# A change to a kernel

A Trainium2 kernel in raw Bass for eight cores. Each change is traced through the code before it is run; then its result is given, and at the end why.

## The inputs

From the reference program:

~~~python
D_MODEL = 1024
BATCH = 1
SEQ = 1024
DEPTH = 2
N_MIXERS = 4
HEAD_DIM = 64
N_HEADS = D_MODEL // HEAD_DIM
D_FF = 4 * D_MODEL
Q_BLOCK = 128
ROPE_THETA = 500000.0
ROT_DIM = HEAD_DIM // 4
RMS_EPS = 1e-6
NEG_INF = -1e30
FORCE_SCORE = 1e9
POOL_WINDOWS = (2, 4, 8, 16)
POOL_GROUP = D_MODEL // len(POOL_WINDOWS)
CONV_WIDTH = 3
NSA_KV_HEADS = 4
NSA_GROUP = N_HEADS // NSA_KV_HEADS
CMP_BLOCK = 32
CMP_STRIDE = 16
SLC_BLOCK = 64
SLC_TOPK = 16
WIN = 512
CMP_HIDDEN = 256
kernel_name = "hybrid_fox_pool_conv_nsa_trunk"
~~~

The reference program's inputs, by name, type and shape, before any split over the cores:

~~~text
x: float32 [1, 1024, 1024]
positions: int32 [1024]
l0_norm_mix: float32 [1024]
l0_fox_w_qkv: float32 [1024, 3072]
l0_fox_w_f: float32 [1024, 16]
l0_fox_b_f: float32 [16]
l0_fox_w_o: float32 [1024, 1024]
l0_norm_mlp: float32 [1024]
l0_mlp_w1: float32 [1024, 4096]
l0_mlp_w2: float32 [4096, 1024]
l1_norm_mix: float32 [1024]
l1_pool_w: float32 [4, 256, 256]
l1_pool_scale: float32 [1024]
l1_norm_mlp: float32 [1024]
l1_mlp_w1: float32 [1024, 4096]
l1_mlp_w2: float32 [4096, 1024]
l2_norm_mix: float32 [1024]
l2_conv_w_in: float32 [1024, 3072]
l2_conv_w: float32 [3, 1024]
l2_conv_w_out: float32 [1024, 1024]
l2_norm_mlp: float32 [1024]
l2_mlp_w1: float32 [1024, 4096]
l2_mlp_w2: float32 [4096, 1024]
l3_norm_mix: float32 [1024]
l3_nsa_w_in: float32 [1024, 2608]
l3_nsa_cmp_pe_k: float32 [32, 64]
l3_nsa_cmp_w1_k: float32 [2048, 256]
l3_nsa_cmp_w2_k: float32 [256, 64]
l3_nsa_cmp_pe_v: float32 [32, 64]
l3_nsa_cmp_w1_v: float32 [2048, 256]
l3_nsa_cmp_w2_v: float32 [256, 64]
l3_nsa_w_o: float32 [1024, 1024]
l3_norm_mlp: float32 [1024]
l3_mlp_w1: float32 [1024, 4096]
l3_mlp_w2: float32 [4096, 1024]
final_norm: float32 [1024]
~~~

## The kernel

This version passes the check below. Parts that the changes do not touch are left out, as marked.

~~~python
from contextlib import ExitStack
import itertools
import numpy as np
import concourse.bass as bass
from concourse import mybir
F32 = mybir.dt.float32
F32R = mybir.dt.float32r
ACT = mybir.ActivationFunctionType
ALU = mybir.AluOpType
CORES = 8
T = 1024
D = 1024
P = 128
KD = D // P
HEADS = 16
HD = 64
PAIRS = HEADS // 2
FF = 4096
NF = FF // P
WINDOWS = (2, 4, 8, 16)
HALO = max(WINDOWS)
OWN = T // CORES
QN = OWN + HALO
Q2 = 2 * QN
FIRST_Q = T - QN
NT = T // P
HALF = 512
VQ = 256
VG = VQ + HEADS
V0_ORDER = (4, 5, 6, 7, 0, 1, 2, 3)
X_PIECES = [(0, HALF, HALF + 2 * P), (0, HALF + 2 * P, T), (0, 0, HALF)] + [(k, 0, T) for k in range(1, KD)]
FIRST_PIECES = len(X_PIECES) - KD + 1
SCALE = HD ** -0.5
EPS = 1e-6
NEG = -1e30
KB = 1024
ARENA = 206 * KB
RING_A, RING_B = 4, 16
SQ_BUFS = 3
STAT_BEHIND = 0
SPLIT_AHEAD = 14
STAT_AT = 14
O_EARLY = 2
O_AHEAD = 5
O_LAST = 4
GROUP = HALF // P
STACK = (slice(0, HALO), slice(32, 32 + HALO), slice(64, 64 + HALO))
STACKED = STACK[2].stop
GROUPS = NF // GROUP
FIRST_GROUPS = 3
KPAIRS = KD // 2
POOL_AT = 6
POOL_EARLY = 1
POOL_BEFORE_STAT = 2
WINDOWS_AHEAD = 4
IDLE_FIRST, IDLE_ROW, IDLE_POOL = 2, 2, 1
FIRST_LIMIT = 8
FIRST_AHEAD = 2
UP1_AHEAD = 15
TAIL_AHEAD = 8
def unit_order():
    order = [("k", 0), ("q", 0)]
    for p in range(PAIRS - 1):
        order += [("q", p + 1), ("k", p + 1)]
        if p in (2, 4):
            order += [("v", p // 2, 0), ("v", p // 2, 1)]
    order += [("v", 3, 0), ("v", 3, 1)]
    order += [("o", j) for j in range(KD)]
    order += [("up0", f) for f in range(NF)]
    for j in range(KD):
        order += [("dn0", j, part) for part in range(NF // KD)]
        if j == POOL_AT:
            order.append(("pool", 0))
    order.append(("pool", 1))
    order += [("up1", c, kk) for kk in range(KPAIRS) for c in range(FIRST_GROUPS)]
    for c in range(FIRST_GROUPS, GROUPS):
        order += [("up1", c, kk) for kk in range(KPAIRS)]
        if c > FIRST_GROUPS:
            order += [("dn1", (c - FIRST_GROUPS - 1) * GROUP + i) for i in range(GROUP)]
    order += [("dn1", f) for f in range((GROUPS - FIRST_GROUPS - 1) * GROUP, NF)]
    return order
UNITS = unit_order()
U = {name: n for n, name in enumerate(UNITS)}
FIRST_B = U["o", 0]
PLAIN = ("o",)
SPLITS = list(itertools.accumulate(int(name[0] not in PLAIN) for name in UNITS))
UP1_ORDER = [name for name in UNITS if name[0] == "up1"]
def build(nc, weights, w_vg, x_t, x_own, b_f, gains, pool_scale, key_cols, mask, tri_in, ident_in, band_in, band_halo_in,
          gain_out, out):
    ctx = ExitStack()
    with ctx:
        def sem(name):
            return ctx.enter_context(nc.semaphore(name))
        base = (nc.sbuf_base + 31) // 32 * 32
        ctx.enter_context(nc.sbuf_tensor("arena", [P, ARENA // 4], F32))
        def at(name, shape, dt, off):
            return nc.alloc_sbuf_tensor_at(name, shape, dt, offset=base + off)
# ... lines 98 to 100 left out
        gain_sb = at("gains", [P, 4 * KD], F32, 3840)
# ... lines 102 to 110 left out
        xr = at("residual", [P, KD * QN], F32, 7 * KB)
        sq_r = at("residual_squares", [P, KD * QN], F32, 7 * KB + 4608)
        GT = NT * HEADS
# ... lines 114 to 117 left out
        XG = 16 * KB
        xg = at("x_gain_parts", [P, 2 * KD * T], F32R, XG)
        VK = 80 * KB
# ... lines 121 to 124 left out
        RA = 112 * KB
        LP = 144 * KB
# ... lines 127 to 132 left out
        OT = 180 * KB
        o_sb = at("attn_out", [P, PAIRS * QN], F32, OT)
        HT = 189 * KB
        q_sb = [at(f"queries{i}", [P, QN], F32, HT + 576 * i) for i in range(2)]
        SC = HT + 4608
# ... lines 138 to 141 left out
        q_half = at("q_half", [P, QN], F32, SC + 8640)
        diag = at("rstd_diagonals", [P, 2 * P], F32, SC)
        idle_in = at("idle_operand", [P, HALF], F32, SC + 1024)
        h_t = at("h_parts", [P, KD * Q2], F32R, HT)
        g_t = at("pool_in_parts", [P, KD * Q2], F32R, OT)
        hid = at("hidden_parts", [P, NF * Q2], F32R, LP)
        z_hi, z_lo = (at(n, [P, D], F32R, HT + 4 * KB * i) for i, n in enumerate(("pool_z_hi", "pool_z_lo")))
        m_t = at("mlp1_in_parts", [P, KD * 2 * OWN], F32R, LP)
        band_hi, band_lo = (at(n, [P, len(WINDOWS) * OWN], F32R, LP + 8 * KB + 2 * KB * i) for i, n in enumerate(
# ... lines 151 to 155 left out
        x_nat = at("x_nat", [P, D], F32, HT)
        y_nat = at("y_nat", [P, D], F32, HT + 4 * KB)
        S2 = 198 * KB
        half_sb = [at(f"half_sb{i}", [P, 2 * QN], F32, S2 + 1152 * i) for i in range(2)]
        act_sb = [at(f"act_sb{i}", [P, 2 * QN], F32, S2 + 2304 + 1152 * i) for i in range(3)]
        both_sb = at("down_halves", [P, 2 * QN], F32, S2)
        z_stack = [at(f"pool_z_halo_parts{g}", [STACKED, 2 * P], F32R, off) for g, off in enumerate(
            (S2 + 1152, S2 + 3200, S2 + 6400, 1536))]
        y_sq = at("y_squares", [P, HALF], F32, S2)
        st_row = at("rstd_own_row", [P, QN], F32, S2 + 5760)
        st_ms = at("own_mean_square", [P, QN], F32, 1536)
        def ring_slot(n, off):
            return (at(f"w_raw{n}", [P, 1024], F32, off), at(f"w_lo{n}", [P, 1024], F32R, off),
                    at(f"w_hi{n}", [P, 1024], F32R, off + 4 * KB))
# ... lines 170 to 174 left out
        slot_q0 = ring_slot("q0", LP + 18432)
        def slot_of(u):
            if u == 1:
                return slot_q0
            return ring_a[(u + RING_A - 1) % RING_A] if u < FIRST_B else ring_b[(u - FIRST_B) % RING_B]
        ps = ctx.enter_context(nc.psum_tensor("acc", [P, 8 * HALF], F32))
        def bank(b, n=HALF):
            return ps[:, b * HALF:b * HALF + n]
# ... lines 183 to 190 left out
        w_hi, w_lo, dn0_used, up1_used, dn1_used = (sem(n) for n in ("w_hi", "w_lo", "dn0_used", "up1_used", "dn1_used"))
# ... lines 192 to 205 left out
        pv_full, o_done = sem("pv_full"), sem("o_done")
        o_full, dn0_full, z_full = sem("o_full"), sem("dn0_full"), sem("z_full")
        x1_step, x2_step, x3_done = sem("x1_step"), sem("x2_step"), sem("x3_done")
        h_hi, h_lo, g_hi, g_lo, m_hi, m_lo = (sem(n) for n in ("h_hi", "h_lo", "g_hi", "g_lo", "m_hi", "m_lo"))
        sq1_step, sq2_done, sq2_added, sq3_done = (sem(n) for n in ("sq1_step", "sq2_done", "sq2_added", "sq3_done"))
        o_stat, dn0_stat, pool_stat = sem("o_stat"), sem("dn0_stat"), sem("pool_stat")
        inv1_step, inv3_step = sem("inv1_step"), sem("inv3_step")
        up_full, up_half, up_sum, up_relu, up_sq, hid_hi, hid_lo = (sem(n) for n in (
            "up_full", "up_half", "up_sum", "up_relu", "up_sq", "hid_hi", "hid_lo"))
        stacks_zeroed = sem("stacks_zeroed")
        z_hi_done, z_lo_done, z_twice_done, band_hi_done, band_lo_done, pooled = (sem(n) for n in (
            "z_hi_done", "z_lo_done", "z_twice_done", "band_hi_done", "band_lo_done", "pooled"))
# ... lines 218 to 229 left out
        PROJ = {name: n for n, name in enumerate(proj)}
        K1_BANK, COL_BANK = 7, 3
        LATER_V_BANKS = (4, 5, 0, 1, 2, 3, 4, 5)
        V_PAIR = {1: 2, 2: 4, 3: PAIRS - 1}
# ... lines 234 to 241 left out
        def proj_bank(n):
            return proj_banks[n]
        PV_BANKS, SUM_BANKS = [6] * (PAIRS - 1) + [4], [6] * (PAIRS - 1) + [5]
        def score_psum(t, half):
            return bank(t // 2 % 2 * 2 + half)[:, t % 2 * QN:(t % 2 + 1) * QN]
        def sum_psum(p):
            return bank(SUM_BANKS[p])[:, QN:Q2]
        O_BANKS, DN0_BANKS = tuple(range(KD)), (6, 7)
        O_STAT_BANK, DN0_STAT_BANKS, POOL_STAT_BANK = 7, (4, 5), 5
        def z_psum(g):
            return bank(g)[:, 0:2 * P], bank(g)[0:HALO, 2 * P:4 * P]
        def pooled_psum(j):
            return bank(4 + j % 4, P)
        BAND_HALVES = [slice(i * 2 * OWN, (i + 1) * 2 * OWN) for i in range(2)]
        SS = VG + 16
        def xr_cols(j, first=0):
            return slice(j * QN + first, (j + 1) * QN)
        def tokens3(a, n, j0, j1, c0, c1):
            return a[:, :].rearrange("p (k n) -> p k n", n=n)[:, j0:j1, c0:c1]
        def up_banks(i):
            v = ps[:, 2 * (i % 3) * HALF:(2 * (i % 3) + 2) * HALF].rearrange("p (b n) -> p b n", n=HALF)
            return v[:, :, 0:QN], v[:, :, QN:Q2]
        def used(u):
            name = UNITS[u]
            what = name[0]
            if what in "vkq":
                last = {"v": ("v", name[1], NT - 1), "k": ("k", name[1], 1), "q": name}[what]
                return proj_full, PROJ[last] + 1
            if what == "o":
                return o_full, name[1] + 1
            if what == "up0":
                return up_full, name[1] // 2 + 1
            if what == "dn0":
                parts = NF // KD - 1
                return (dn0_used, parts * name[1] + name[2] + 1) if name[2] < parts else (dn0_full, name[1] + 1)
            if what == "pool":
                return z_full, 2 * name[1] + 2
            if what == "up1":
                return up1_used, UP1_ORDER.index(name) + 1
            return dn1_used, name[1] + 1
        def split_limits():
# ... lines 283 to 286 left out
            limits["dn0", KD - 1] = limits["dn0", KD - 2]
            for j in range(KD):
                limits["pool", j] = limits["dn0", KD - 1] + max(0, j - WINDOWS_AHEAD + 1)
            for i in range(NF // 2):
                limits["up0", i, 0] = U["up0", 2 * i] + min(5 + i, SPLIT_AHEAD)
                limits["up0", i, 1] = U["up0", 2 * i] + 1 + min(5 + i, SPLIT_AHEAD)
            limits["first"] = U["up1", FIRST_GROUPS - 1, KPAIRS - 1] + FIRST_LIMIT
            limits["up1", FIRST_GROUPS - 1] = limits["first"] + FIRST_AHEAD
            for c in range(FIRST_GROUPS, GROUPS):
# ... lines 296 to 301 left out
        LIMIT = split_limits()
        @block.sync
        def _(sp):
# ... lines 305 to 346 left out
            for u in range(RING_A, len(UNITS)):
                load_unit(u)
                if u == RING_A + 1:
                    sp.wait_ge(ncol_done, 1)
                    sp.dma_start(xr[:, :], x_own).then_inc(xr_s, 16)
                if u == U["up1", FIRST_GROUPS, 0]:
                    sp.wait_ge(dn0_full, KD)
# ... lines 354 to 360 left out
        def _(gp):
            gp.memset(ones[:, :], 1.0).then_inc(consts_ready, 1)
            gp.memset(idle_in[:, :], 1.0).then_inc(idle_ready, 1)
            gp.memset(gate_e[:, 0:HEADS], 0.0).then_inc(e_zeroed, 1)
            for p in range(PAIRS):
                gp.wait_ge(max_step, 3 * p + 3)
                gp.partition_all_reduce(max_all[:, :], max_tmp[p % 2][:, 0:Q2], P, bass.bass_isa.ReduceOp.max).then_inc(max_done, 1)
            n = KD * QN
            gp.wait_ge(x1_step, KD)
            gp.wait_ge(up_full, 4)
            gp.tensor_tensor(sq_r[:, :], xr[:, :], xr[:, :], ALU.mult).then_inc(sq1_step, 1)
            for step in range(3):
                n //= 2
                gp.wait_ge(sq1_step, step + 1)
                gp.tensor_tensor(sq_r[:, 0:n], sq_r[:, 0:n], sq_r[:, n:2 * n], ALU.add).then_inc(sq1_step, 1)
            gp.wait_ge(hid_lo, NF // 2)
            gp.wait_ge(inv1_step, 2)
            for g in range(len(WINDOWS)):
                gp.memset(z_stack[g][:, :].bitcast(F32), 0.0).then_inc(stacks_zeroed, 1)
            for j in range(1, KD - 1):
                if j == 1:
                    gp.wait_ge(sq2_done, 1)
                else:
                    gp.wait_ge(sq2_added, j - 1)
                gp.wait_ge(sq2_done, j + 1)
                gp.tensor_tensor(sq_r[:, 0:QN], sq_r[:, 0:QN], sq_r[:, j * QN:(j + 1) * QN], ALU.add).then_inc(sq2_added, 1)
            gp.wait_ge(dn0_full, KD)
            gp.memset(band_stack[:, :].bitcast(F32), 0.0).then_inc(stacks_zeroed, 1)
        def split_wait(eng, u):
            if u < FIRST_B:
                eng.wait_ge(w_in_a[(u + RING_A - 1) % RING_A], 16 * (u // RING_A + 1))
            else:
                b = u - FIRST_B
                eng.wait_ge(w_in_b[b % RING_B], 16 * (b // RING_B + 1))
        @block.scalar
        def _(act):
            split_at = [0]
            def split_until(n):
                for u in range(split_at[0], min(n, len(UNITS))):
                    split_at[0] = u + 1
                    if UNITS[u][0] in PLAIN:
                        continue
                    raw, _, hi = slot_of(u)
                    split_wait(act, u)
                    act.activation(hi[:, :], raw[:, :], ACT.Copy).then_inc(w_hi, 1)
            def root(i, n, ms, rt):
                act.wait_ge(ms_done, i + 1)
                act.activation(rt[:, 0:n], ms[:, 0:n], ACT.Sqrt).then_inc(rt_done, 1)
            def v_part(q, t):
                n = PROJ["v", q, t]
                act.wait_ge(proj_full, n + 1)
                if q == 0:
                    act.wait_ge(gate_step, 1 if t >= 4 else 2)
                elif t == 0:
                    act.wait_ge(pv_full, 2 * q)
                act.activation(v_sb[:, t * VQ:(t + 1) * VQ], bank(proj_bank(n), VQ), ACT.Copy,
                               scale=rstd_col[:, t:t + 1]).then_inc(v_done, 1)
            def k_part(p, c):
                n = PROJ["k", p, c]
                act.wait_ge(proj_full, n + 1)
                act.activation(k_sb[:, c * HALF:(c + 1) * HALF], bank(proj_bank(n)), ACT.Copy).then_inc(k_done, 1)
            def q_halves(p):
                n = PROJ["q", p]
                act.wait_ge(proj_full, n + 1)
                if p:
                    act.wait_ge(q_step, 2 * p - 1)
                act.activation(q_half[:, :], ps[:, proj_bank(n) * HALF + QN:proj_bank(n) * HALF + Q2], ACT.Copy).then_inc(q_half_done, 1)
# ... lines 428 to 462 left out
            def logits(p, t):
                act.wait_ge(s_full, NT // 2 * p + t // 2 + 1)
                for half in range(2):
                    act.activation(logit[p % 2][:, t * Q2 + half * QN:t * Q2 + (half + 1) * QN], score_psum(t, half), ACT.Identity,
                                   bias=ncol[:, t * HEADS + 2 * p + half:t * HEADS + 2 * p + half + 1],
                                   scale=key_scale[:, t:t + 1]).then_inc(s_used, 1)
            def probs(p, h):
                act.wait_ge(sub_done, 2 * p + h + 1)
                c = slice(h * NT * Q2 // 2, (h + 1) * NT * Q2 // 2)
                act.activation(logit[p % 2][:, c], logit[p % 2][:, c], ACT.Exp).then_inc(exp_done, 1)
# ... lines 473 to 525 left out
            for j in range(KD):
                split_until(LIMIT["o", j])
                act.wait_ge(x1_step, j + 1)
                act.activation(h_t[:, j * Q2:j * Q2 + QN], xr[:, xr_cols(j)], ACT.Copy, scale=gain_sb[:, KD + j:KD + j + 1]).then_inc(h_hi, 1)
            def hid_part(i):
                act.wait_ge(up_sq, i + 1)
                act.activation(tokens3(hid, Q2, 2 * i, 2 * i + 2, 0, QN), act_sb[i % 3][:, :].rearrange("p (b n) -> p b n", n=QN),
                               ACT.Copy).then_inc(hid_hi, 1)
            act.activation(fin[:, 6:7], ones[:, 0:1], ACT.Sqrt).then_inc(consts_ready, 1)
            for i in range(NF // 2):
                a = act_sb[i % 3]
                act.wait_ge(up_full, i + 1)
                if i >= 2:
                    act.wait_ge(up_sum, i - 1)
                act.activation(half_sb[i % 2][:, :].rearrange("p (b n) -> p b n", n=QN), up_banks(i)[1], ACT.Copy).then_inc(up_half, 1)
                if i:
                    hid_part(i - 1)
                split_until(LIMIT["up0", i, 0])
                act.wait_ge(up_sum, i + 1)
                act.activation(a[:, :], a[:, :], ACT.Relu).then_inc(up_relu, 1)
                split_until(LIMIT["up0", i, 1])
                act.wait_ge(up_relu, i + 1)
                act.activation(a[:, :], a[:, :], ACT.Square).then_inc(up_sq, 1)
            hid_part(NF // 2 - 1)
            def z_part(g):
                act.wait_ge(z_full, g + 1)
                act.wait_ge(stacks_zeroed, len(WINDOWS))
                own, halo = z_psum(g)
                act.activation(z_stack[g][STACK[0], :], halo, ACT.Copy).then_inc(z_hi_done, 1)
                act.activation(z_hi[:, g * 2 * P:(g + 1) * 2 * P], own, ACT.Copy).then_inc(z_hi_done, 1)
                act.wait_ge(z_hi_done, 2 * g + 1)
                act.activation(z_stack[g][STACK[2], :], z_stack[g][STACK[0], :].bitcast(F32), ACT.Copy).then_inc(z_twice_done, 1)
            for j in range(KD):
                act.wait_ge(x2_step, 3 * j + 3)
                act.activation(sq_r[:, j * QN:(j + 1) * QN], xr[:, xr_cols(j)], ACT.Square).then_inc(sq2_done, 1)
                act.activation(g_t[:, j * Q2:j * Q2 + QN], xr[:, xr_cols(j)], ACT.Copy,
                               scale=gain_sb[:, 2 * KD + j:2 * KD + j + 1]).then_inc(g_hi, 1)
                if j == POOL_AT:
                    for g in range(POOL_EARLY):
# ... lines 565 to 572 left out
            for c in BAND_HALVES:
                act.activation(band_hi[:, c], band[:, c], ACT.Copy, scale=pool_rstd[:, 0:1]).then_inc(band_hi_done, 1)
                if c.start == 0:
                    act.wait_ge(stacks_zeroed, len(WINDOWS) + 1)
                    for r in STACK[0:2]:
                        act.activation(band_stack[r, :], band_halo[:, :], ACT.Copy, scale=pool_rstd[0:HALO, 1:2]).then_inc(band_hi_done, 1)
            for g in range(POOL_BEFORE_STAT, len(WINDOWS)):
                z_part(g)
            for j in range(KD):
                act.wait_ge(x3_done, j + 1)
                act.activation(m_t[:, j * 2 * OWN:j * 2 * OWN + OWN], xr[:, xr_cols(j, HALO)], ACT.Copy,
                               scale=gain_sb[:, 3 * KD + j:3 * KD + j + 1]).then_inc(m_hi, 1)
                act.activation(sq_r[:, j * OWN:(j + 1) * OWN], xr[:, xr_cols(j, HALO)], ACT.Square).then_inc(sq3_done, 1)
                split_until(LIMIT["pool", j])
            split_until(LIMIT["first"])
            for b in range(2):
                act.wait_ge(nat_full, b + 1)
                act.activation(x_nat[:, b * HALF:(b + 1) * HALF], bank(4 + b), ACT.Copy).then_inc(nat_done, 1)
            def positive(c):
                act.wait_ge(up1_used, UP1_ORDER.index(("up1", c, KPAIRS - 1)) + 1)
                if c >= 3:
                    act.wait_ge(turned, c - 2)
                act.activation(hid_nat[c % 3][:, :], bank(c % 4), ACT.Relu).then_inc(relu1, 1)
                act.wait_ge(relu1, c + 1)
                act.activation(hid_nat[c % 3][:, :], hid_nat[c % 3][:, :], ACT.Square).then_inc(sq1, 1)
            def hid1_part(c):
                act.wait_ge(turned, c + 1)
                if c >= 3:
                    act.wait_ge(dn1_used, GROUP * (c - 2))
                act.activation(tokens3(hid1[c % 3], 2 * OWN, 0, GROUP, 0, OWN), bank(4 + c % 2).rearrange("p (i n) -> p i n", n=OWN),
                               ACT.Copy).then_inc(hid1_hi, 1)
# ... lines 604 to 624 left out
        def _(dve):
            split_at = [0]
            def split_until(n):
                for u in range(split_at[0], min(n, len(UNITS))):
                    split_at[0] = u + 1
                    if UNITS[u][0] in PLAIN:
                        continue
                    raw, lo, hi = slot_of(u)
                    dve.wait_ge(w_hi, SPLITS[u])
                    dve.tensor_tensor(lo[:, :], raw[:, :], hi[:, :].bitcast(F32), ALU.subtract).then_inc(w_lo, 1)
# ... lines 635 to 647 left out
            def q_scaled(p):
                dve.wait_ge(q_half_done, p + 1)
                dve.tensor_tensor(q_sb[p % 2][:, :], bank(proj_bank(PROJ["q", p]), QN), q_half[:, :], ALU.add).then_inc(q_step, 1)
                dve.wait_ge(q_step, 2 * p + 1)
                if p == 0:
                    dve.wait_ge(row_done, 1)
                dve.tensor_tensor(q_sb[p % 2][:, :], q_sb[p % 2][:, :], rstd_row[:, :], ALU.mult).then_inc(q_step, 1)
            def squares_sum(k):
                if k >= 2:
                    dve.wait_ge(sq_added, k - 1)
                dve.wait_ge(sq_done, k + 1)
                dve.tensor_tensor(sq_sum[:, :], (sq_x[0] if k == 1 else sq_sum)[:, :], sq_x[k % SQ_BUFS][:, :], ALU.add).then_inc(sq_added, 1)
# ... lines 660 to 676 left out
            def gate_rows(t0, t1):
                dve.tensor_tensor(g3(gate_z)[:, t0:t1], ps[:, :].rearrange("p (t n) -> p t n", n=HALF)[:, t0:t1, VQ:VG],
                                  rstd_col[:, t0:t1].unsqueeze(2).broadcast_to([P, t1 - t0, HEADS]), ALU.mult).then_inc(gate_step, 1)
# ... lines 680 to 710 left out
            def inverse_sums(p):
                dve.wait_ge(sum_full, p + 1)
                if p:
                    dve.wait_ge(o_done, p)
                dve.reciprocal(row_inv[:, :], sum_psum(p)).then_inc(inv_done, 1)
            def attn_out(p):
                dve.wait_ge(inv_done, p + 1)
                dve.wait_ge(pv_full, p + 1)
                dve.tensor_tensor(o_sb[:, p * QN:(p + 1) * QN], bank(PV_BANKS[p], QN), row_inv[:, :], ALU.mult).then_inc(o_done, 1)
# ... lines 720 to 734 left out
            def shifted(p, h):
                dve.wait_ge(max_done, p + 1)
                v = logit[p % 2][:, :].rearrange("p (t n) -> p t n", n=Q2)[:, h * NT // 2:(h + 1) * NT // 2, :]
                dve.tensor_tensor(v, v, max_all[:, :].unsqueeze(1).broadcast_to([P, NT // 2, Q2]),
                                  ALU.subtract).then_inc(sub_done, 1)
            def sums(p):
                n = NT * Q2
                dve.wait_ge(exp_done, 2 * p + 2)
                if p:
                    dve.wait_ge(sum_full, p)
                for step in range(3):
                    n //= 2
                    if step:
                        dve.wait_ge(sum_step, 3 * p + step)
                    a = logit[p % 2] if step == 0 else sum_tmp
                    dve.tensor_tensor(sum_tmp[:, 0:n], a[:, 0:n], a[:, n:2 * n], ALU.add).then_inc(sum_step, 1)
# ... lines 751 to 788 left out
            for j in range(KD):
                x = xr[:, xr_cols(j)]
                dve.wait_ge(o_full, j + 1)
                dve.tensor_tensor(x, bank(O_BANKS[j], QN), x, ALU.add).then_inc(x1_step, 1)
                split_until(LIMIT["o", j])
                dve.wait_ge(h_hi, j + 1)
                dve.scalar_tensor_tensor(h_t[:, j * Q2 + QN:(j + 1) * Q2], x, gain_sb[:, KD + j:KD + j + 1],
                                         h_t[:, j * Q2:j * Q2 + QN].bitcast(F32), ALU.mult, ALU.subtract).then_inc(h_lo, 1)
            def hid_part(i):
                dve.wait_ge(hid_hi, i + 1)
                dve.tensor_tensor(tokens3(hid, Q2, 2 * i, 2 * i + 2, QN, Q2), act_sb[i % 3][:, :].rearrange("p (b n) -> p b n", n=QN),
                                  tokens3(hid, Q2, 2 * i, 2 * i + 2, 0, QN).bitcast(F32), ALU.subtract).then_inc(hid_lo, 1)
            for i in range(NF // 2):
                dve.wait_ge(up_half, i + 1)
                if i >= 3:
                    dve.wait_ge(hid_lo, i - 2)
                dve.tensor_tensor(act_sb[i % 3][:, :].rearrange("p (b n) -> p b n", n=QN), up_banks(i)[0],
                                  half_sb[i % 2][:, :].rearrange("p (b n) -> p b n", n=QN), ALU.add).then_inc(up_sum, 1)
                split_until(LIMIT["up0", i, 0])
                if i:
                    hid_part(i - 1)
                split_until(LIMIT["up0", i, 1])
                if i == STAT_AT // 2 + 2:
                    dve.wait_ge(o_stat, 1)
                    dve.tensor_scalar(st_ms[:, :], bank(O_STAT_BANK, QN), 1.0 / D, EPS, ALU.mult, ALU.add).then_inc(inv1_step, 1)
                    dve.wait_ge(inv1_step, 1)
                    dve.reciprocal(st_row[:, :], st_ms[:, :]).then_inc(inv1_step, 1)
            hid_part(NF // 2 - 1)
            def z_part(g):
                own, halo = z_psum(g)
                c = slice(g * 2 * P, (g + 1) * 2 * P)
                dve.wait_ge(z_hi_done, 2 * g + 2)
                dve.tensor_tensor(z_lo[:, c], own, z_hi[:, c].bitcast(F32), ALU.subtract).then_inc(z_lo_done, 1)
                dve.tensor_tensor(z_stack[g][STACK[1], :], halo, z_stack[g][STACK[0], :].bitcast(F32), ALU.subtract).then_inc(z_lo_done, 1)
            dve.wait_ge(inv1_step, 2)
            for j in range(KD):
                x = xr[:, xr_cols(j)]
                dve.wait_ge(dn0_full, j + 1)
                dve.tensor_tensor(both_sb[:, :].rearrange("p (b n) -> p b n", n=QN),
                                  bank(DN0_BANKS[j % 2], Q2).rearrange("p (b n) -> p b n", n=QN),
                                  st_row[:, :].unsqueeze(1).broadcast_to([P, 2, QN]), ALU.mult).then_inc(x2_step, 1)
                for half in range(2):
                    dve.wait_ge(x2_step, 3 * j + 1 + half)
                    dve.tensor_tensor(x, both_sb[:, half * QN:(half + 1) * QN], x, ALU.add).then_inc(x2_step, 1)
                dve.wait_ge(g_hi, j + 1)
                dve.scalar_tensor_tensor(g_t[:, j * Q2 + QN:(j + 1) * Q2], x, gain_sb[:, 2 * KD + j:2 * KD + j + 1],
                                         g_t[:, j * Q2:j * Q2 + QN].bitcast(F32), ALU.mult, ALU.subtract).then_inc(g_lo, 1)
                if j == POOL_AT:
                    for g in range(POOL_EARLY):
# ... lines 838 to 842 left out
            for i, c in enumerate(BAND_HALVES):
                dve.wait_ge(band_hi_done, 1 if i == 0 else 4)
                dve.scalar_tensor_tensor(band_lo[:, c], band[:, c], pool_rstd[:, 0:1], band_hi[:, c].bitcast(F32), ALU.mult,
                                         ALU.subtract).then_inc(band_lo_done, 1)
                if i == 0:
                    dve.wait_ge(band_hi_done, 2)
                    dve.scalar_tensor_tensor(band_stack[STACK[2], :], band_halo[:, :], pool_rstd[0:HALO, 1:2],
                                             band_stack[STACK[0], :].bitcast(F32), ALU.mult, ALU.subtract).then_inc(band_lo_done, 1)
            def m_part(j):
                dve.wait_ge(m_hi, j + 1)
                dve.scalar_tensor_tensor(m_t[:, j * 2 * OWN + OWN:(j + 1) * 2 * OWN], xr[:, xr_cols(j, HALO)],
                                         gain_sb[:, 3 * KD + j:3 * KD + j + 1], m_t[:, j * 2 * OWN:j * 2 * OWN + OWN].bitcast(F32),
                                         ALU.mult, ALU.subtract).then_inc(m_lo, 1)
            dve.wait_ge(pscale_s, 16)
            for j in range(KD):
                x = xr[:, xr_cols(j, HALO)]
                dve.wait_ge(pooled, j + 1)
                dve.scalar_tensor_tensor(x, pooled_psum(j), pscale_sb[:, j:j + 1], x, ALU.mult, ALU.add).then_inc(x3_done, 1)
                if POOL_EARLY + j + 1 < len(WINDOWS):
                    z_part(POOL_EARLY + j + 1)
# ... lines 863 to 866 left out
            def hid1_part(c):
                dve.wait_ge(hid1_hi, c + 1)
                h = hid1[c % 3]
                dve.tensor_tensor(tokens3(h, 2 * OWN, 0, GROUP, OWN, 2 * OWN), bank(4 + c % 2).rearrange("p (i n) -> p i n", n=OWN),
                                  tokens3(h, 2 * OWN, 0, GROUP, 0, OWN).bitcast(F32), ALU.subtract).then_inc(hid1_lo, 1)
# ... lines 872 to 910 left out
        def _(pe):
            xg_hi_t = lambda k, c0, n: xg[:, k * T + c0:k * T + c0 + n]
            xg_lo_t = lambda k, c0, n: xg[:, (KD + k) * T + c0:(KD + k) * T + c0 + n]
            def bank_free(n):
                if proj_bank(n) < 4:
                    pe.wait_ge(s_used, 2 * NT * (V_PAIR[proj[n][1]] + 1) - 4 * (proj_bank(n) < 2))
                    return
                name = proj[max(m for m in range(n) if proj_bank(m) == proj_bank(n))]
                pe.wait_ge(*{"v": lambda: (v_done, NT * name[1] + (V0_ORDER.index(name[2]) if name[1] == 0 else name[2]) + 1),
                             "k": lambda: (k_done, 2 * name[1] + name[2] + 1),
                             "q": lambda: (q_step, 2 * name[1] + 1)}[name[0]]())
# ... lines 922 to 936 left out
            def values(q, t):
                for k in range(KD):
                    value_step(q, t, k)
# ... lines 940 to 953 left out
            def keys(p, c):
                for k in range(KD):
                    key_step(p, c, k)
# ... lines 957 to 973 left out
            def sums(p):
                pe.wait_ge(sum_step, 3 * p + 3)
                if SUM_BANKS[p] in PV_BANKS[:p]:
                    pe.wait_ge(o_done, p)
                if p == PAIRS - 1:
                    pe.wait_ge(v_done, NT * (PAIRS // 2))
                for half in range(2):
                    mm = pe.matmul(sum_psum(p)[half * HD:(half + 1) * HD, :], ones[:, 0:HD], sum_tmp[:, half * QN:(half + 1) * QN],
                                   start=True, stop=True)
                mm.then_inc(sum_full, 1)
# ... lines 984 to 1006 left out
            def weighted_values(p):
# ... lines 1008 to 1012 left out
                for t in range(NT):
                    pe.wait_ge(v_done, NT * (p // 2) + t + 1 if p > 1 else NT)
                    if t % 4 == 0:
                        pe.wait_ge(exp_done, 2 * p + t // 4 + 1)
                    for half in range(2):
                        c, q = t * VQ + p % 2 * P + half * HD, t * Q2 + half * QN
                        mm = pe.matmul(out_v[half * HD:(half + 1) * HD, :], v_sb[:, c:c + HD], logit[p % 2][:, q:q + QN],
                                       start=(t == 0), stop=(t == NT - 1))
                mm.then_inc(pv_full, 1)
            def token_step(dst, w, lo, hi, src, k, first, last):
                wide = lambda: pe.matmul(dst[:, 0:Q2], hi[:, w], src[:, k * Q2:(k + 1) * Q2], start=first, stop=last)
                if first:
                    wide()
                mm = pe.matmul(dst[:, 0:QN], lo[:, w], src[:, k * Q2:k * Q2 + QN], start=False, stop=False)
                return mm if first else wide()
            def idle(b, n, src):
                for _ in range(n):
                    pe.matmul(bank(b), ones[:, :], src[:, :], start=True, stop=True)
# ... lines 1031 to 1034 left out
                def first_row(tiles):
                    pe.wait_ge(vg_hi_done, 1)
                    pe.wait_ge(xg_hi, n + 1)
                    for t in tiles:
                        pe.matmul(bank(t, VG), xg_hi_t(0, t * P, P), vg_hi[:, 0:VG], start=True, stop=False)
                    pe.wait_ge(xg_lo, n + 1)
                    for t in tiles:
                        pe.matmul(bank(t, VG), xg_lo_t(0, t * P, P), vg_hi[:, 0:VG], start=False, stop=False)
                    pe.wait_ge(vg_lo_done, 1)
                    for t in tiles:
                        pe.matmul(bank(t, VG), xg_hi_t(0, t * P, P), vg_lo[:, 0:VG], start=False, stop=False)
# ... lines 1046 to 1098 left out
            def attn_product(j, k):
                u = U["o", j]
                if k == 0:
                    split_wait(pe, u)
                if j == 0 or k == PAIRS - 1:
                    pe.wait_ge(o_done, k + 1)
                mm = pe.matmul(bank(O_BANKS[j], QN), slot_of(u)[0][:, k * P:(k + 1) * P], o_sb[:, k * QN:(k + 1) * QN],
                               start=(k == 0), stop=(k == PAIRS - 1))
                if k == PAIRS - 1:
                    mm.then_inc(o_full, 1)
# ... lines 1109 to 1116 left out
            def up(f, k):
                i, half = divmod(f, 2)
                u = U["up0", f]
                _, lo, hi = slot_of(u)
                if k == 0:
                    pe.wait_ge(w_lo, SPLITS[u])
                    if half == 0 and i >= 3:
                        pe.wait_ge(up_sum, i - 2)
                if f == 0:
                    pe.wait_ge(h_lo, max(k + 1, 2))
                mm = token_step(bank(2 * (i % 3) + half), slice(k * P, (k + 1) * P), lo, hi, h_t, k, k == 0, k == KD - 1)
                if half and k == KD - 1:
                    mm.then_inc(up_full, 1)
            for k in range(KD):
                up(0, k)
# ... lines 1132 to 1138 left out
            def pool_product(g):
                u = U["pool", g // 2]
                _, lo, hi = slot_of(u)
                pe.wait_ge(w_lo, SPLITS[u])
                pe.wait_ge(g_lo, 2 * g + 2)
                pe.wait_ge(up_sum, NF // 2)
                for out_z, first, last in zip(z_psum(g), (HALO, 0), (QN, HALO)):
                    for kt in range(2):
                        x = (2 * g + kt) * Q2
# ... lines 1148 to 1153 left out
            def pool_windows(j):
# ... lines 1155 to 1161 left out
                pe.wait_ge(band_hi_done, 3)
                pe.wait_ge(band_lo_done, 2 if g < 2 else 3)
                if j >= 4:
                    pe.wait_ge(x3_done, j - 3)
# ... lines 1166 to 1169 left out
            pe.wait_ge(inv1_step, 1)
            for j in range(KD):
                if j >= 2:
                    pe.wait_ge(x2_step, 3 * (j - 2) + 1)
                for part in range(NF // KD):
                    u = U["dn0", j, part]
                    _, lo, hi = slot_of(u)
                    pe.wait_ge(w_lo, SPLITS[u])
                    for kk in range(KD):
                        k = part * KD + kk
                        if j == 0 and k % 2 == 0:
                            pe.wait_ge(hid_lo, k // 2 + 1)
                        mm = token_step(bank(DN0_BANKS[j % 2]), slice(kk * P, (kk + 1) * P), lo, hi, hid, k, k == 0, k == NF - 1)
                    mm.then_inc(*((dn0_used, 1) if part < NF // KD - 1 else (dn0_full, 1)))
                if j == POOL_AT:
                    for g in range(POOL_EARLY):
                        pool_product(g)
            def stat(first, last, start):
                for i, c in enumerate((HALO, 0)):
                    mm = pe.matmul(bank(DN0_STAT_BANKS[i], 1), sq_r[:, first + c:first + c + P], ones[:, 0:1], start=start, stop=last)
                mm.then_inc(dn0_stat, 1)
# ... lines 1191 to 1198 left out
            def up_group(c, k):
                u = U["up1", c, k // 2]
                _, lo, hi = slot_of(u)
                if k % 2 == 0:
                    pe.wait_ge(w_lo, SPLITS[u])
                if k == 0 and c >= 4:
                    pe.wait_ge(relu1, c - 3)
# ... lines 1206 to 1212 left out
            def turn(c):
                pe.wait_ge(sq1, c + 1)
                if c >= 2:
                    pe.wait_ge(hid1_lo, c - 1)
                else:
                    pe.wait_ge(nat_done, c + 1)
                if c == 1:
                    pe.wait_ge(inv3_step, 1)
                for i in range(GROUP):
                    mm = pe.transpose(bank(4 + c % 2)[:, i * P:(i + 1) * P], hid_nat[c % 3][:, i * P:(i + 1) * P], ident[:, :])
                mm.then_inc(turned, 1)
# ... lines 1224 to 1281 left out
    first = (CORES - 1 - core) * OWN
# ... lines 1283 to 1296 left out
    def tiles(w, c0, n):
        return w.reshape(-1, P, w.shape[1])[:, :, c0:c0 + n].transpose(1, 0, 2).reshape(P, -1)
# ... lines 1299 to 1303 left out
        "up0": lambda f: tiles(w1_0, f * P, P),
        "dn0": lambda j, part: tiles(w2_0[part * D:(part + 1) * D], j * P, P),
# ... lines 1306 to 1310 left out
def kernel(**inputs):
# ... lines 1312 to 1326 left out
    for core in range(CORES):
# ... lines 1328 to 1339 left out
    args = [nc.dram_tensor(f"in_{n}", cores[0][n].shape, F32, kind="ExternalInput").ap() for n in names]
    args.append(nc.dram_tensor("out", (OWN, D), F32, kind="ExternalOutput").ap())
# ... lines 1342 to 1345 left out
~~~

## The check

Each version is built for the chip and then run in the instruction-level simulator with its race detector on. The run must end, and the outputs must be finite and agree with the reference within bounds. A version can fail by a data race, a semaphore race, a deadlock, NaN or inf, wrong values, a read of memory that it has not written, or a refusal by the build. The simulator fills memory that was never written with NaN and refuses most reads of bytes that still belong to an earlier tile. The race detector takes semaphore waits and drains, with what follows from them, as order. Queue order serves between TensorE's matmuls and transposes, except in the row-tile case below; on another engine it does not order a compute instruction's write after an earlier compute instruction's read, whatever the distance. It also counts as data races, when nothing orders them, two engines on one PSUM bank and 32-partition quadrant, reads included; two matmuls from different row tiles of one tiling mode into one bank and quadrant; and two Pool instructions in which different Q7 cores both read or both write the same 16 partitions, the cores being counted from each operand's start partition. A wait on an engine's compute instruction covers its earlier compute instructions. Most reads of SBUF or PSUM bytes last written under another tensor's name are refused, padding included.

## Change 1, to the kernel above

~~~diff
--- before.py
+++ after.py
@@ -82,7 +82,7 @@
 UNITS = unit_order()
 U = {name: n for n, name in enumerate(UNITS)}
 FIRST_B = U["o", 0]
-PLAIN = ("o",)
+PLAIN = ("o", "up0", "dn0")
 SPLITS = list(itertools.accumulate(int(name[0] not in PLAIN) for name in UNITS))
 UP1_ORDER = [name for name in UNITS if name[0] == "up1"]
 def build(nc, weights, w_vg, x_t, x_own, b_f, gains, pool_scale, key_cols, mask, tri_in, ident_in, band_in, band_halo_in,
@@ -142,9 +142,9 @@
         q_half = at("q_half", [P, QN], F32, SC + 8640)
         diag = at("rstd_diagonals", [P, 2 * P], F32, SC)
         idle_in = at("idle_operand", [P, HALF], F32, SC + 1024)
-        h_t = at("h_parts", [P, KD * Q2], F32R, HT)
+        h_t = at("mlp_in", [P, KD * QN], F32, HT)
         g_t = at("pool_in_parts", [P, KD * Q2], F32R, OT)
-        hid = at("hidden_parts", [P, NF * Q2], F32R, LP)
+        hid = at("hidden", [P, NF * QN], F32, LP)
         z_hi, z_lo = (at(n, [P, D], F32R, HT + 4 * KB * i) for i, n in enumerate(("pool_z_hi", "pool_z_lo")))
         m_t = at("mlp1_in_parts", [P, KD * 2 * OWN], F32R, LP)
         band_hi, band_lo = (at(n, [P, len(WINDOWS) * OWN], F32R, LP + 8 * KB + 2 * KB * i) for i, n in enumerate(
@@ -156,9 +156,8 @@
         x_nat = at("x_nat", [P, D], F32, HT)
         y_nat = at("y_nat", [P, D], F32, HT + 4 * KB)
         S2 = 198 * KB
-        half_sb = [at(f"half_sb{i}", [P, 2 * QN], F32, S2 + 1152 * i) for i in range(2)]
+        down_sb = at("down_scaled", [P, QN], F32, S2)
         act_sb = [at(f"act_sb{i}", [P, 2 * QN], F32, S2 + 2304 + 1152 * i) for i in range(3)]
-        both_sb = at("down_halves", [P, 2 * QN], F32, S2)
         z_stack = [at(f"pool_z_halo_parts{g}", [STACKED, 2 * P], F32R, off) for g, off in enumerate(
             (S2 + 1152, S2 + 3200, S2 + 6400, 1536))]
         y_sq = at("y_squares", [P, HALF], F32, S2)
@@ -206,12 +205,12 @@
         pv_full, o_done = sem("pv_full"), sem("o_done")
         o_full, dn0_full, z_full = sem("o_full"), sem("dn0_full"), sem("z_full")
         x1_step, x2_step, x3_done = sem("x1_step"), sem("x2_step"), sem("x3_done")
-        h_hi, h_lo, g_hi, g_lo, m_hi, m_lo = (sem(n) for n in ("h_hi", "h_lo", "g_hi", "g_lo", "m_hi", "m_lo"))
+        h_done, hid_done = sem("h_done"), sem("hid_done")
+        g_hi, g_lo, m_hi, m_lo = (sem(n) for n in ("g_hi", "g_lo", "m_hi", "m_lo"))
         sq1_step, sq2_done, sq2_added, sq3_done = (sem(n) for n in ("sq1_step", "sq2_done", "sq2_added", "sq3_done"))
         o_stat, dn0_stat, pool_stat = sem("o_stat"), sem("dn0_stat"), sem("pool_stat")
         inv1_step, inv3_step = sem("inv1_step"), sem("inv3_step")
-        up_full, up_half, up_sum, up_relu, up_sq, hid_hi, hid_lo = (sem(n) for n in (
-            "up_full", "up_half", "up_sum", "up_relu", "up_sq", "hid_hi", "hid_lo"))
+        up_full, up_relu = sem("up_full"), sem("up_relu")
         stacks_zeroed = sem("stacks_zeroed")
         z_hi_done, z_lo_done, z_twice_done, band_hi_done, band_lo_done, pooled = (sem(n) for n in (
             "z_hi_done", "z_lo_done", "z_twice_done", "band_hi_done", "band_lo_done", "pooled"))
@@ -260,7 +259,7 @@
             return a[:, :].rearrange("p (k n) -> p k n", n=n)[:, j0:j1, c0:c1]
         def up_banks(i):
             v = ps[:, 2 * (i % 3) * HALF:(2 * (i % 3) + 2) * HALF].rearrange("p (b n) -> p b n", n=HALF)
-            return v[:, :, 0:QN], v[:, :, QN:Q2]
+            return v[:, :, 0:QN]
         def used(u):
             name = UNITS[u]
             what = name[0]
@@ -287,9 +286,6 @@
             limits["dn0", KD - 1] = limits["dn0", KD - 2]
             for j in range(KD):
                 limits["pool", j] = limits["dn0", KD - 1] + max(0, j - WINDOWS_AHEAD + 1)
-            for i in range(NF // 2):
-                limits["up0", i, 0] = U["up0", 2 * i] + min(5 + i, SPLIT_AHEAD)
-                limits["up0", i, 1] = U["up0", 2 * i] + 1 + min(5 + i, SPLIT_AHEAD)
             limits["first"] = U["up1", FIRST_GROUPS - 1, KPAIRS - 1] + FIRST_LIMIT
             limits["up1", FIRST_GROUPS - 1] = limits["first"] + FIRST_AHEAD
             for c in range(FIRST_GROUPS, GROUPS):
@@ -373,7 +369,7 @@
                 n //= 2
                 gp.wait_ge(sq1_step, step + 1)
                 gp.tensor_tensor(sq_r[:, 0:n], sq_r[:, 0:n], sq_r[:, n:2 * n], ALU.add).then_inc(sq1_step, 1)
-            gp.wait_ge(hid_lo, NF // 2)
+            gp.wait_ge(hid_done, NF // 2)
             gp.wait_ge(inv1_step, 2)
             for g in range(len(WINDOWS)):
                 gp.memset(z_stack[g][:, :].bitcast(F32), 0.0).then_inc(stacks_zeroed, 1)
@@ -526,27 +522,13 @@
             for j in range(KD):
                 split_until(LIMIT["o", j])
                 act.wait_ge(x1_step, j + 1)
-                act.activation(h_t[:, j * Q2:j * Q2 + QN], xr[:, xr_cols(j)], ACT.Copy, scale=gain_sb[:, KD + j:KD + j + 1]).then_inc(h_hi, 1)
-            def hid_part(i):
-                act.wait_ge(up_sq, i + 1)
-                act.activation(tokens3(hid, Q2, 2 * i, 2 * i + 2, 0, QN), act_sb[i % 3][:, :].rearrange("p (b n) -> p b n", n=QN),
-                               ACT.Copy).then_inc(hid_hi, 1)
+                act.activation(h_t[:, j * QN:(j + 1) * QN], xr[:, xr_cols(j)], ACT.Copy, scale=gain_sb[:, KD + j:KD + j + 1]).then_inc(h_done, 1)
             act.activation(fin[:, 6:7], ones[:, 0:1], ACT.Sqrt).then_inc(consts_ready, 1)
             for i in range(NF // 2):
-                a = act_sb[i % 3]
                 act.wait_ge(up_full, i + 1)
-                if i >= 2:
-                    act.wait_ge(up_sum, i - 1)
-                act.activation(half_sb[i % 2][:, :].rearrange("p (b n) -> p b n", n=QN), up_banks(i)[1], ACT.Copy).then_inc(up_half, 1)
-                if i:
-                    hid_part(i - 1)
-                split_until(LIMIT["up0", i, 0])
-                act.wait_ge(up_sum, i + 1)
-                act.activation(a[:, :], a[:, :], ACT.Relu).then_inc(up_relu, 1)
-                split_until(LIMIT["up0", i, 1])
-                act.wait_ge(up_relu, i + 1)
-                act.activation(a[:, :], a[:, :], ACT.Square).then_inc(up_sq, 1)
-            hid_part(NF // 2 - 1)
+                if i >= 3:
+                    act.wait_ge(hid_done, i - 2)
+                act.activation(act_sb[i % 3][:, :].rearrange("p (b n) -> p b n", n=QN), up_banks(i), ACT.Relu).then_inc(up_relu, 1)
             def z_part(g):
                 act.wait_ge(z_full, g + 1)
                 act.wait_ge(stacks_zeroed, len(WINDOWS))
@@ -556,7 +538,7 @@
                 act.wait_ge(z_hi_done, 2 * g + 1)
                 act.activation(z_stack[g][STACK[2], :], z_stack[g][STACK[0], :].bitcast(F32), ACT.Copy).then_inc(z_twice_done, 1)
             for j in range(KD):
-                act.wait_ge(x2_step, 3 * j + 3)
+                act.wait_ge(x2_step, 2 * j + 2)
                 act.activation(sq_r[:, j * QN:(j + 1) * QN], xr[:, xr_cols(j)], ACT.Square).then_inc(sq2_done, 1)
                 act.activation(g_t[:, j * Q2:j * Q2 + QN], xr[:, xr_cols(j)], ACT.Copy,
                                scale=gain_sb[:, 2 * KD + j:2 * KD + j + 1]).then_inc(g_hi, 1)
@@ -791,29 +773,15 @@
                 dve.wait_ge(o_full, j + 1)
                 dve.tensor_tensor(x, bank(O_BANKS[j], QN), x, ALU.add).then_inc(x1_step, 1)
                 split_until(LIMIT["o", j])
-                dve.wait_ge(h_hi, j + 1)
-                dve.scalar_tensor_tensor(h_t[:, j * Q2 + QN:(j + 1) * Q2], x, gain_sb[:, KD + j:KD + j + 1],
-                                         h_t[:, j * Q2:j * Q2 + QN].bitcast(F32), ALU.mult, ALU.subtract).then_inc(h_lo, 1)
-            def hid_part(i):
-                dve.wait_ge(hid_hi, i + 1)
-                dve.tensor_tensor(tokens3(hid, Q2, 2 * i, 2 * i + 2, QN, Q2), act_sb[i % 3][:, :].rearrange("p (b n) -> p b n", n=QN),
-                                  tokens3(hid, Q2, 2 * i, 2 * i + 2, 0, QN).bitcast(F32), ALU.subtract).then_inc(hid_lo, 1)
             for i in range(NF // 2):
-                dve.wait_ge(up_half, i + 1)
-                if i >= 3:
-                    dve.wait_ge(hid_lo, i - 2)
-                dve.tensor_tensor(act_sb[i % 3][:, :].rearrange("p (b n) -> p b n", n=QN), up_banks(i)[0],
-                                  half_sb[i % 2][:, :].rearrange("p (b n) -> p b n", n=QN), ALU.add).then_inc(up_sum, 1)
-                split_until(LIMIT["up0", i, 0])
-                if i:
-                    hid_part(i - 1)
-                split_until(LIMIT["up0", i, 1])
+                a = act_sb[i % 3]
+                dve.wait_ge(up_relu, i + 1)
+                dve.tensor_tensor(hid[:, 2 * i * QN:(2 * i + 2) * QN], a[:, :], a[:, :], ALU.mult).then_inc(hid_done, 1)
                 if i == STAT_AT // 2 + 2:
                     dve.wait_ge(o_stat, 1)
                     dve.tensor_scalar(st_ms[:, :], bank(O_STAT_BANK, QN), 1.0 / D, EPS, ALU.mult, ALU.add).then_inc(inv1_step, 1)
                     dve.wait_ge(inv1_step, 1)
                     dve.reciprocal(st_row[:, :], st_ms[:, :]).then_inc(inv1_step, 1)
-            hid_part(NF // 2 - 1)
             def z_part(g):
                 own, halo = z_psum(g)
                 c = slice(g * 2 * P, (g + 1) * 2 * P)
@@ -824,12 +792,9 @@
             for j in range(KD):
                 x = xr[:, xr_cols(j)]
                 dve.wait_ge(dn0_full, j + 1)
-                dve.tensor_tensor(both_sb[:, :].rearrange("p (b n) -> p b n", n=QN),
-                                  bank(DN0_BANKS[j % 2], Q2).rearrange("p (b n) -> p b n", n=QN),
-                                  st_row[:, :].unsqueeze(1).broadcast_to([P, 2, QN]), ALU.mult).then_inc(x2_step, 1)
-                for half in range(2):
-                    dve.wait_ge(x2_step, 3 * j + 1 + half)
-                    dve.tensor_tensor(x, both_sb[:, half * QN:(half + 1) * QN], x, ALU.add).then_inc(x2_step, 1)
+                dve.tensor_tensor(down_sb[:, :], bank(DN0_BANKS[j % 2], QN), st_row[:, :], ALU.mult).then_inc(x2_step, 1)
+                dve.wait_ge(x2_step, 2 * j + 1)
+                dve.tensor_tensor(x, down_sb[:, :], x, ALU.add).then_inc(x2_step, 1)
                 dve.wait_ge(g_hi, j + 1)
                 dve.scalar_tensor_tensor(g_t[:, j * Q2 + QN:(j + 1) * Q2], x, gain_sb[:, 2 * KD + j:2 * KD + j + 1],
                                          g_t[:, j * Q2:j * Q2 + QN].bitcast(F32), ALU.mult, ALU.subtract).then_inc(g_lo, 1)
@@ -1019,12 +984,6 @@
                         mm = pe.matmul(out_v[half * HD:(half + 1) * HD, :], v_sb[:, c:c + HD], logit[p % 2][:, q:q + QN],
                                        start=(t == 0), stop=(t == NT - 1))
                 mm.then_inc(pv_full, 1)
-            def token_step(dst, w, lo, hi, src, k, first, last):
-                wide = lambda: pe.matmul(dst[:, 0:Q2], hi[:, w], src[:, k * Q2:(k + 1) * Q2], start=first, stop=last)
-                if first:
-                    wide()
-                mm = pe.matmul(dst[:, 0:QN], lo[:, w], src[:, k * Q2:k * Q2 + QN], start=False, stop=False)
-                return mm if first else wide()
             def idle(b, n, src):
                 for _ in range(n):
                     pe.matmul(bank(b), ones[:, :], src[:, :], start=True, stop=True)
@@ -1117,14 +1076,14 @@
             def up(f, k):
                 i, half = divmod(f, 2)
                 u = U["up0", f]
-                _, lo, hi = slot_of(u)
                 if k == 0:
-                    pe.wait_ge(w_lo, SPLITS[u])
+                    split_wait(pe, u)
                     if half == 0 and i >= 3:
-                        pe.wait_ge(up_sum, i - 2)
+                        pe.wait_ge(up_relu, i - 2)
                 if f == 0:
-                    pe.wait_ge(h_lo, max(k + 1, 2))
-                mm = token_step(bank(2 * (i % 3) + half), slice(k * P, (k + 1) * P), lo, hi, h_t, k, k == 0, k == KD - 1)
+                    pe.wait_ge(h_done, k + 1)
+                mm = pe.matmul(bank(2 * (i % 3) + half, QN), slot_of(u)[0][:, k * P:(k + 1) * P], h_t[:, k * QN:(k + 1) * QN],
+                               start=(k == 0), stop=(k == KD - 1))
                 if half and k == KD - 1:
                     mm.then_inc(up_full, 1)
             for k in range(KD):
@@ -1141,7 +1100,7 @@
                 _, lo, hi = slot_of(u)
                 pe.wait_ge(w_lo, SPLITS[u])
                 pe.wait_ge(g_lo, 2 * g + 2)
-                pe.wait_ge(up_sum, NF // 2)
+                pe.wait_ge(hid_done, NF // 2)
                 for out_z, first, last in zip(z_psum(g), (HALO, 0), (QN, HALO)):
                     for kt in range(2):
                         x = (2 * g + kt) * Q2
@@ -1170,16 +1129,16 @@
             pe.wait_ge(inv1_step, 1)
             for j in range(KD):
                 if j >= 2:
-                    pe.wait_ge(x2_step, 3 * (j - 2) + 1)
+                    pe.wait_ge(x2_step, 2 * (j - 2) + 1)
                 for part in range(NF // KD):
                     u = U["dn0", j, part]
-                    _, lo, hi = slot_of(u)
-                    pe.wait_ge(w_lo, SPLITS[u])
+                    split_wait(pe, u)
                     for kk in range(KD):
                         k = part * KD + kk
                         if j == 0 and k % 2 == 0:
-                            pe.wait_ge(hid_lo, k // 2 + 1)
-                        mm = token_step(bank(DN0_BANKS[j % 2]), slice(kk * P, (kk + 1) * P), lo, hi, hid, k, k == 0, k == NF - 1)
+                            pe.wait_ge(hid_done, k // 2 + 1)
+                        mm = pe.matmul(bank(DN0_BANKS[j % 2], QN), slot_of(u)[0][:, kk * P:(kk + 1) * P], hid[:, k * QN:(k + 1) * QN],
+                                       start=(k == 0), stop=(k == NF - 1))
                     mm.then_inc(*((dn0_used, 1) if part < NF // KD - 1 else (dn0_full, 1)))
                 if j == POOL_AT:
                     for g in range(POOL_EARLY):
~~~

### Trace

1. Hunks in order.
- `PLAIN` gains "up0" and "dn0", which changes `SPLITS`, both `split_until` loops and the counts on `w_hi` and `w_lo`.
- `h_t` becomes F32 [P, 1152], `hid` F32 [P, 4608].
- `half_sb` and `both_sb` go; `down_sb` appears at S2.
- Semaphores `h_hi/h_lo`, `hid_hi/hid_lo`, `up_half/up_sum/up_sq` give way to `h_done`, `hid_done`, `up_relu`.
- `up_banks` returns one view. The "up0" limits go.
- gp waits `hid_done`.
- ACT: one copy into `h_t`, one Relu per pair out of PSUM; `x2_step` is counted by 2.
- DVE: the square goes straight into `hid`; one multiply and one add per down block.
- PE: `token_step` goes; `up` and `dn0` are single F32 matmuls on the raw slot; the waits are renamed.

2. Are the raw slots filled under the name that is read? `ring_slot` puts `w_raw` and `w_lo` on the same bytes. For a plain unit neither `split_until` loop writes `hi` or `lo`, since both hit `continue`. PE reads `slot_of(u)[0]`, the raw name, after `split_wait(pe, u)`. For up0 0, b = 8: `w_in_b[8]` >= 16. For up0 8, b = 16: slot 0, value 32. For dn0 (7,3): order index 8 + 32 + 28 + 1 + 3 = 72, slot 8, value 80. The unit pool 0 sits at b = 68 and is counted in b. The body of `load_unit` is left out; `used(u)` names `up_full`, `dn0_used` or `dn0_full`, and each still follows the last matmul on the unit. A later load that waits on it lands after PE's wait, so the slot semaphore is not met by another load's increments. Closed as far as printed.

3. Do the split counts still agree? ACT increments `w_hi` once per non-plain unit, DVE increments `w_lo` likewise, and all waits use `SPLITS[u]` from the same `PLAIN`. Does dropping the up0 limits starve pool 0? The largest old one was U["up0",30] + 1 + 14, i.e. 45 units past up0 0, exclusive, so it stopped inside dn0 (13 units of it). Pool 0 lies 60 units past up0 0. It was never covered by the removed calls, so its split comes from the later limits, whose values are not altered. The bodies holding those calls are partly left out. Before a new `hi` is written, ACT's `split_wait` follows a load that follows PE's last use of the slot, and PE finishes matmuls in order.

4. Bytes. QN = 144, Q2 = 288. `h_t`: 8*144*4 = 4608, ending exactly at SC. `hid`: 32*144*4 = 18432, ending at `LP + 18432`. Both shrink. `down_sb` covers S2 to S2+576; `z_stack[0]` starts at S2+1152, `act_sb` at S2+2304, `st_row` at S2+5760. The concurrent gp memsets do not touch `down_sb`.

5. `h_t` over `q_sb`: ACT writes at j = 0 after `x1_step` 1; DVE had waited `o_full` 1, which PE's earlier score matmuls precede. Reader: PE `up(0, k)` waits `h_done` k+1, for k = 0, 4, 7 the values 1, 5, 8. The old wait was at least 2; is the weaker first one enough? `up(0,0)` writes bank 0. `h_done` 1 follows `x1_step` 1, which is DVE's read of bank 0. Its block 0 of `h_t` is written whole by that one activation. By k = 7 the wait is 8, covering DVE's reads of banks 1 to 7 before f = 1 writes bank 1 and before the norm statistic uses bank 7.

6. Can DVE alter `xr` while ACT still copies it for `h_t`? The `h_hi` wait is gone. DVE's first write of `xr` in the down loop waits `dn0_full` 1; PE reached that through `h_done` 8. gp's square of `xr` is followed by `sq1_step`; the statistic matmul's wait lies in an omitted line, but DVE's `wait_ge(inv1_step, 2)` follows `o_stat`. That chain is not touched.

7. The up loop. i = 0: PE fills banks 0 and 1, `up_full` 1; ACT Relu reads [P, 2, 144] from them into `act_sb[0]`, `up_relu` 1; DVE squares into `hid[:, 0:288]`, `hid_done` 1. i = 3: PE waits `up_relu` 1 before rewriting bank 0, so ACT's read is over; ACT waits `hid_done` 1 before rewriting `act_sb[0]`, so DVE's read is over, and ACT's own earlier write too. i = 15: PE waits `up_relu` 13, ACT waits `hid_done` 13; slots 0, banks 0 and 1. No cycle: PE at i needs ACT at i-3, ACT needs DVE at i-3. DVE no longer touches banks 0 to 5 here, so no bank has ACT and DVE together.

8. First write of `act_sb` is now by ACT rather than DVE. `act_sb[1]` spans S2+3456 to S2+4608; `q_half` sits at HT+4608+8640 = S2+4032. DVE's last read of `q_half` precedes its `x1_step` increments, and ACT waited on 8 of them. gp's reductions were awaited by DVE through `max_done`. Likewise DVE writes `hid` over LP bytes of the attention phase after `up_relu` 1, behind PE's `up_full` 1 and ACT's earlier exponentials.

9. At i = 9 DVE waits `o_stat` 1. The exact place of the statistic is in omitted lines, with `STAT_AT` 14; `up_relu` 10 already needs f = 19 issued. gp's inputs, `x1_step` 8 and `up_full` 4, come earlier. `st_ms` is then read after `inv1_step` 1. No stall visible.

10. Down loop on PE. j = 0, k = 0, 16, 30 wait `hid_done` 1, 9, 16; k indexes `hid[:, k*QN:]`, and f = 2i + b is what the square stored at (2i + b)*QN. `start` only at k = 0, `stop` at 31. Both operands are F32. The bank is 6 or 7; j = 2 waits `x2_step` 1, j = 7 waits 11 = 2*5+1, the multiply that read the bank of j = 5. Bank 7's statistic was read before `inv1_step` 1, which PE waits.

11. Down loop on DVE. j: multiply gives 2j+1, add waits 2j+1 and gives 2j+2. Is the rewrite of `down_sb` at j = 1 ordered after the add that read it at j = 0? Queue order does not serve. DVE waits `g_hi` 1, ACT issued it behind `x2_step` 2, which is that add. The same chain covers `g_t`'s read of x. For j = 7 ACT waits 16 = the final count, reachable.

12. gp: `hid_done` 16 follows DVE's last read of `act_sb`, before the memset of `z_stack[1]` at S2+3200; ACT now never reads `act_sb`. `pool_product` writes banks 0 to 3 after `hid_done` 16, which follows Relu 16; the old `up_sum` 16 said the same. Later statistics in banks 4 and 5 come behind the down blocks.

13. Legality: Relu from PSUM to F32 SBUF is allowed for ScalarE; the square has both inputs starting at partition 0 in one tensor, so no quadrant mismatch. Arithmetic: relu(x)² times 1/ms equals the earlier normalisation, and full F32 products replace the three-part sum.

14. Unseen lines could still name `x2_step` with the old factor, or `token_step`; no printed line does. Forecast: nothing met fails. The riskiest new access is the reuse of `down_sb` on DVE, closed by `dve.wait_ge(g_hi, j + 1)` with ACT's `wait_ge(x2_step, 2 * j + 2)`; the run should end with correct values.

Verdict before the run: it passes the check (chance of passing: 88 in 100).

### Result

The version failed with a data race.

~~~text
PsumBankConflict: PSUM bank conflict (core 0): PE WRITE(acc) and the earlier DVE READ(acc) both use PSUM bank 1, partitions 0-31, and nothing orders them: the earlier instruction is DVE instruction #183 and engine PE is only synchronized with DVE instructions through #182.
Prior Instruction I-1829 : DVE TensorTensor wait:S[o_full]>=2 out=[dt.float32@residual_62_set+144:[[1152, 128], [1, 144]]] in=[dt.float32@acc_set+512:[[4096, 128], [1, 144]], dt.float32@residual_62_set+144:[[1152, 128], [1, 144]]] op=AluOpType.add  update:S[x1_step]++1
Current Instruction I-4102 :  PE Matmult wait:S[w_in_b9]>=16 out=[dt.float32@acc_set+512:[[4096, 128], [1, 144]]] in=[dt.float32@mlp_in_103_set:[[1152, 128], [1, 144]], dt.float32@w_rawb9_171_set:[[1024, 128], [1, 128]]] start_tensor_calc=True stop_tensor_calc=False tile_size=(128, 128) tile_position=(0, 0) 
~~~

## Trying a fix

PE's write of bank 1 is not ordered after DVE #183, which reads bank 1 as `bank(O_BANKS[1], QN)` after `o_full` 2 and gives `x1_step` 2. The write waits `w_in_b9` >= 16 and starts a group, so it is `up(1, 0)`: unit up0 1 has b = 9. PE knows DVE only through #182, the add of j = 0, so it has only `h_done` 1. Likely a left-out line calls `up(1, k)` between the steps of `up(0, k)`. Step 5 of the trace assumed all of f = 0 came first. The change set this off by replacing `max(k + 1, 2)` with `k + 1`. Before f = 1 starts, PE needs `h_done` 2, which follows ACT's wait on `x1_step` 2. Restoring the minimum on the new semaphore supplies it. The other printed bank waits keep equivalents.

~~~diff
--- before.py
+++ after.py
@@ -1082,5 +1082,5 @@
                         pe.wait_ge(up_relu, i - 2)
                 if f == 0:
-                    pe.wait_ge(h_done, k + 1)
+                    pe.wait_ge(h_done, max(k + 1, 2))
                 mm = pe.matmul(bank(2 * (i % 3) + half, QN), slot_of(u)[0][:, k * P:(k + 1) * P], h_t[:, k * QN:(k + 1) * QN],
                                start=(k == 0), stop=(k == KD - 1))
~~~

`up(0, 0)` now waits `h_done` 2, behind `x1_step` 2 and so behind #183, and `up(1, 0)` follows it on PE. ACT's second copy needs only `o_full` 2 through DVE, and all attention products precede the up units, so no cycle appears. No count or space changes. Banks 2 and 3 stay behind later waits if the left-out order is the old one. A second fault in left-out lines, such as an old `x2_step` factor, remains the risk. Chance of passing: 88 in 100.

The patched version passed the check.

The run confirms that `h_done` 2 before `up(0, 0)` closes the report (simulator only, no chip run). The patch cures the fault. It gives up any overlap of `up(0, 0)` with the second add and copy. A wait for `h_done` 2 in `up` at f = 1, k = 0 could keep that overlap, untested. The calls of `up(1, k)` and of the attention products are in left-out lines. The report still shows that `up(1, 0)` was issued before the wait of `up(0, 1)`: that wait for `h_done` 2 would have given PE the order after #183.

## Why change 1 failed

The check's rule on two engines in one PSUM bank and quadrant decides the case. The floor on `h_lo` had protected the read before the change. The Trainium skill's PSUM page says that a TensorE write beside a VectorE read there raises `PSUM_COLLISION` and mostly gives the reader wrong data. A late DVE could also read the overwritten sum, so a chip could be harmed (not run).

The trace in hindsight. Step 5 went wrong. It asked the right question, "is the weaker first one enough?", and closed it with "By k = 7 the wait is 8, covering DVE's reads of banks 1 to 7 before f = 1 writes bank 1". The printed loop shows `up(0, k)` but does not show that f = 1 comes only after it.

What could have been checked was the removed floor in `pe.wait_ge(h_lo, max(k + 1, 2))`. It changes the wait only at k = 0, where the operand slice needs just 1. The extra count points to something other than that slice, and f = 1 writes `bank(2 * (i % 3) + half)`, whose earlier reader is the second add. Under `if f == 0`, f = 1 has no wait of its own for that read.

Step 14 then falls too: "nothing met fails" is false, and the `down_sb` reuse was not the riskiest access.

To carry over. When a change lowers a wait whose floor exceeds what its own operand needs, find which other access the extra count covered, such as the last reader of a PSUM bank here. Look also at the neighbouring instructions that carry no wait of their own, without assuming their issue order.
